# A change to a kernel

A Trainium2 kernel in Tile. Each change is traced through the code before it is run; then its result is given, and at the end why.

## The inputs

From the reference program:

~~~python
D_MODEL = 2048
BATCH = 1
SEQ = 256
DEPTH = 1
CONV_WIDTH = D_MODEL // 2
DW_CONV_SIZE = 31
SG_WIDTH = D_MODEL // 2
SG_CHUNK = 128
SG_GROUPS = 8
SG_GROUP_DIM = SG_WIDTH // SG_GROUPS
N_HEADS = D_MODEL // 128
N_KV_GROUPS = 4
HEADS_PER_GROUP = N_HEADS // N_KV_GROUPS
HEAD_DIM = D_MODEL // 32
CMP_BLOCK = 32
CMP_STRIDE = 16
CMP_HIDDEN = 4 * HEAD_DIM
SLC_BLOCK = 64
SLC_TOP_N = 16
WINDOW = 512
NSA_Q_BLOCK = 64
D_FF = 5632
FFN_CONV_SIZE = 3
A_IN = 2 * CONV_WIDTH
B_IN = 2 * SG_WIDTH
Q_IN = N_HEADS * HEAD_DIM
KV_IN = 6 * N_KV_GROUPS * HEAD_DIM
NSA_GATE_IN = 3 * N_HEADS
MERGE_IN = 3 * D_MODEL
N_IN = A_IN + B_IN + Q_IN + KV_IN + NSA_GATE_IN + MERGE_IN
EPS = 1e-6
NEG = -1e30
FORCE = 1e4
kernel_name = "hybrid_conformer_gmlp_nsa_block"
~~~

The reference program's inputs, by name, type and shape:

~~~text
x: float32 [1, 256, 2048]
norm_mix_pre: float32 [1, 2048]
norm_mix_post: float32 [1, 2048]
norm_ffn_pre: float32 [1, 2048]
norm_ffn_post: float32 [1, 2048]
w_in: float32 [1, 2048, 12848]
conv_a_w: float32 [1, 31, 1024]
conv_a_b: float32 [1, 1024]
ln_a_g: float32 [1, 1024]
ln_a_b: float32 [1, 1024]
w_a_out: float32 [1, 1024, 2048]
ln_b_g: float32 [1, 1024]
ln_b_b: float32 [1, 1024]
sg_w: float32 [1, 8, 128, 128]
sg_b: float32 [1, 8, 128]
w_b_out: float32 [1, 1024, 2048]
cmp_pe_k: float32 [1, 32, 64]
cmp_w1_k: float32 [1, 32, 64, 256]
cmp_w2_k: float32 [1, 256, 64]
cmp_pe_v: float32 [1, 32, 64]
cmp_w1_v: float32 [1, 32, 64, 256]
cmp_w2_v: float32 [1, 256, 64]
w_c_out: float32 [1, 1024, 2048]
w_o: float32 [1, 2048, 2048]
w_up: float32 [1, 2048, 11264]
ffn_conv_w: float32 [1, 3, 11264]
ffn_conv_b: float32 [1, 11264]
w_down: float32 [1, 5632, 2048]
~~~

## The kernel

This version passes the check below. Parts that the changes do not touch are left out, as marked.

~~~python
from collections import deque
from contextlib import ExitStack
import concourse.bass as bass
import concourse.tile as tile
from concourse import mybir
from concourse._compat import with_exitstack
F32 = mybir.dt.float32
R = mybir.dt.float32r
AF = mybir.ActivationFunctionType
ALU = mybir.AluOpType
AX = mybir.AxisListType
PSUM = bass.MemoryType.PSUM
D = 2048
T = 256
KT = 16
FF = 5632
NFT = FF // 128
EPS = 1e-6
# ... lines 19 to 25 stand in the diff
TINY = 1e-30
NEG = -1e30
C_NMP, C_NFP, C_CW, C_CB, C_LG, C_LB, C_PK, C_PV, C_FW, C_FB = 0, 16, 32, 280, 288, 296, 304, 320, 336, 600
N_FP = 688
# ... lines 30 to 36 stand in the diff
    P0 = ctx.enter_context(tc.tile_pool(name="p0", bufs=1))
    PS = ctx.enter_context(tc.tile_pool(name="ps", bufs=4, space=PSUM))
    marks = set()
    PB = {}
    def banks(single, double):
        if PB:
            PB["ctx"].close()
        PB["ctx"] = ctx.enter_context(ExitStack())
        PB["pool"] = PB["ctx"].enter_context(tc.tile_pool(name=f"pb{single}{len(marks)}", bufs=single, space=PSUM))
        PB["double"] = double
    def bank(shape, name):
        return PB["pool"].tile(shape, F32, tag="bg", name=name)
    def two_banks(shape, name):
        return PB["pool"].tile(shape, F32, tag="bg2", bufs=PB["double"], name=name)
    def row(i0, n):
        return bass.AP(tensor=rows.tensor, offset=rows.offset + i0, ap=[[0, 128], [1, n]])
    bg = deque()
    debt = [0.0]
    def pump(ns):
        debt[0] = min(debt[0], 0.0) + ns if not bg else debt[0] + ns
        while bg and debt[0] > 0:
            try:
                debt[0] -= next(bg[0])
            except StopIteration:
                bg.popleft()
    uid = [0]
    behind = []
    def fetch(src, n):
        uid[0] += 1
        raw = P0.tile([128, 1024], F32, tag="wraw", bufs=5, name=f"wraw{uid[0]}")
        fetched[0] = nc.sync.dma_start(raw[:, :n], src).ins
        return raw
    fetched = [None]
    def split2(raw):
        hi = P0.tile([128, 1024], R, tag="whi", bufs=4, name="s" + raw.name)
        lo = P0.tile([128, 1024], R, tag="wlo", bufs=4, name="r" + raw.name)
# ... lines 73 to 79 left out
    def chained():
        order = ExitStack()
        for ins in chain:
            order.enter_context(tc.issue_after(ins))
        return order
    def piece(src, n, into=None):
        raw = fetch(src, n)
        if into:
            hl = into.pop(0)
            hi, lo = hl[:, 0], hl[:, 1]
        else:
            hi = P0.tile([128, 1024], R, tag="whi", bufs=4, name=f"whi{uid[0]}")
            lo = P0.tile([128, 1024], R, tag="wlo", bufs=4, name=f"wlo{uid[0]}")
        with ExitStack() as order:
            if behind:
                for ins in behind.pop(0):
                    order.enter_context(tc.issue_after(ins))
            else:
                order.enter_context(tc.high_priority(offset=int(PR)))
            S.activation(hi[:, :n], raw[:, :n], AF.Copy)
            V.tensor_sub(lo[:, :n], raw[:, :n], hi[:, :n].bitcast(F32))
        return hi, lo
# ... lines 102 to 105 left out
        ps = PS.tile([128, 2, T], F32, tag="acc", name=f"ps{uid[0]}")
# ... lines 107 to 109 left out
        for run in lumps(ps, ws, mov):
            run()
    def lumps(ps, ws, mov, t=None):
        ts = slice(0, T) if t is None else slice(t * 128, t * 128 + 128)
# ... lines 114 to 128 left out
    pe_last = [None]
    def in_line(work, *args):
        with tc.issue_after(pe_last[0]):
            pe_last[0] = work(*args)
    def mm_t(ps, xh, xl, hi, lo, first, last):
        PE.matmul(ps, lhsT=xh, rhs=hi, start=first, stop=False)
        PE.matmul(ps, lhsT=xh, rhs=lo, start=False, stop=False)
        return PE.matmul(ps, lhsT=xl, rhs=hi, start=False, stop=last).ins
    def until(name):
        while name not in marks:
            try:
                debt[0] -= next(bg[0])
            except StopIteration:
                bg.popleft()
# ... lines 143 to 146 left out
    def fsum(ps, dst, scale=1.0, rb=None):
        t1 = T1["pool"].tile([128, T], F32, tag="q", bufs=T1["bufs"], name=f"t1_{uid[0]}")
        with tc.high_priority(offset=int(PR)):
# ... lines 150 to 164 left out
        V.scalar_tensor_tensor(y, t, 1.5, y, op0=ALU.add, op1=ALU.mult)
# ... lines 166 to 170 left out
    P1 = P1c.enter_context(tc.tile_pool(name="p1", bufs=1))
    T1["pool"], T1["bufs"] = P1, 12
    def q1(name, shape=(128, T)):
        return P1.tile(list(shape), F32, tag="q", bufs=12, name=name)
    def s16(pool, shape, dt, name):
        return pool.tile(shape, dt, tag="s16", bufs=1 if pool is P0 else 3, name=name)
    def s8(shape, dt, name):
        return P1.tile(shape, dt, tag="s8", bufs=4, name=name)
# ... lines 179 to 198 left out
    ident = idn
# ... lines 200 to 202 left out
    wp0 = PS.tile([128, 512], F32, tag="acc", name="warm0")
    for i in range(int(NW0)):
        PE.matmul(wp0, lhsT=wz[:, 0:128], rhs=wz, start=True, stop=True)
# ... lines 206 to 210 left out
        return dg, V.tensor_scalar(dg, ident, r, None, op0=ALU.mult).ins
    def norm1(parts, nm, n=1):
        v = PZ.tile([128, n], F32, tag=f"ssv{n}", bufs=4, name="ssv" + nm)
        V.reduce_sum(v, parts, axis=AX.X)
# ... lines 215 to 217 left out
    junk = P0.tile([128, 512], mybir.dt.bfloat16, name="junk")
    hT = P0.tile([128, KT, 2, T], R, tag="hT", name="hT")
# ... lines 220 to 235 left out
    hb = hbr[:, 0:2304].rearrange("p (j c) -> p j c", j=8)
    rb = hbr[:, 2304:2560]
    rh = PZ.tile([128, 2], F32, name="rh")
# ... lines 239 to 263 left out
        with tc.high_priority(offset=int(PR)):
# ... lines 265 to 273 left out
        with tc.high_priority(offset=int(PR)):
# ... lines 275 to 279 left out
    pv = {(cb, t): PS.tile([128, 512], F32, tag="acc", name=f"pv{cb}_{t}") for cb in range(2) for t in range(2)}
    tss = [slice(t * 128, t * 128 + 128) for t in range(2)]
    for k in range(KT):
        for j, cb in ((k, 0), (k, 1)) if k < 14 else ((14, 0), (15, 0)) if k == 15 else ():
# ... lines 284 to 328 left out
        hi, lo = parts[j]
# ... lines 330 to 334 left out
        st = P1.tile([128, 2, 2, 6], F32, name="bst")
# ... lines 336 to 359 left out
        js = (2 * i, 2 * i + 1)
# ... lines 361 to 375 left out
        acc = q1("lnm")
# ... lines 377 to 382 left out
        acc = q1("lnv")
# ... lines 384 to 420 left out
        S.activation(tg, tg, AF.Tanh, scale=0.5)
# ... lines 422 to 550 left out
    pvs = [[PS.tile([128, 304 if b == 0 else 256], F32, tag="acc", name=f"pvs{t}{b}") for b in range(2)]
           for t in range(2)]
    for b, (w, each, a0) in enumerate(((304, 3, 0), (256, 4, KT * 304))):
        for k0 in range(0, KT, each):
# ... lines 555 to 568 left out
    V.tensor_scalar(gsgf, gsgf, 1.0, 0.5, op0=ALU.add, op1=ALU.mult)
# ... lines 570 to 574 left out
    Ct_box = {}
# ... lines 576 to 589 left out
        V.reduce_max(m, e, axis=AX.X)
# ... lines 591 to 595 left out
        V.reduce_sum(m, e, axis=AX.X)
        V.tensor_scalar(m, m, TINY, None, op0=ALU.max)
# ... lines 598 to 609 left out
    def in_turns(work):
        last = None
        for out, lhsT, rhs, start, stop in work:
            with ExitStack() as order:
                if last is not None:
                    order.enter_context(tc.issue_after(last))
                last = PE.matmul(out, lhsT=lhsT, rhs=rhs, start=start, stop=stop, skip_group_check=True).ins
    half = [slice(0, 64), slice(64, 128)]
    class Unit:
        def __init__(self, qt, gg, br):
            self.at = qt, gg, br
            self.nm = f"{qt}{gg}{br}"
# ... lines 622 to 641 left out
        def weights(self):
            qt, gg, br = self.at
            e, m, nk = self.e, self.m, (qt + 1) * 128
            for j in range(4):
                for r in range(2):
                    S.activation(e[r][:, j, 0:nk], e[r][:, j, 0:nk], AF.Exp, bias=m[:, r, j:j + 1],
                                 accum_out=m[:, r, 4 + j:5 + j])
            V.tensor_scalar(m[:, :, 4:8], m[:, :, 4:8], TINY, None, op0=ALU.max)
            V.reciprocal(m[:, :, 4:8], m[:, :, 4:8])
            c0 = 16 * (br + 1) + 8 * gg
            V.tensor_mul(m[:, :, 4:8], m[:, :, 4:8], gsg[:, qt, c0:c0 + 8].rearrange("p (r j) -> p r j", r=2))
            yield 500
            for j in range(4):
                for r in range(2):
                    S.activation(e[r][:, j, 0:nk], e[r][:, j, 0:nk], AF.Copy, scale=m[:, r, 4 + j:5 + j])
                    yield 30
        def values(self, O):
            qt, gg, br = self.at
            e, pt = self.e, self.pt
            for kb in range(qt + 1):
                pp = two_banks([128, 2, 4, 128], f"pp{self.nm}{kb}")
                for r in range(2):
                    for j in range(4):
                        PE.transpose(pp[:, r, j], e[r][:, j, kb * 128:kb * 128 + 128], ident)
                for r in range(2):
                    with ExitStack() as order:
                        if r:
                            order.enter_context(tc.issue_after(a))
                        a = S.activation(pt[r][:, kb], pp[:, r].rearrange("p j t -> p (j t)"), AF.Copy).ins
                yield 200
            if br == 0:
                for j in range(4):
                    PE.matmul(O[:, j], lhsT=vbd[:, gg, j], rhs=pct[qt][:, gg], start=(j == 0), stop=False,
                              skip_group_check=True)
            in_turns([(O[half[r]].rearrange("p j t -> p (j t)"),
                       vsw[:, kb, br * 256 + (2 * gg + r) * 64:br * 256 + (2 * gg + r) * 64 + 64], pt[r][:, kb],
                       False, (br, kb, r) == (1, 0, 0)) for kb in range(qt, -1, -1) for r in (1, 0)])
            yield 200
            if br == 0:
                return
            Ct = Ct_box["t"]
            ch = Ct[:, gg * 4:gg * 4 + 4, 0, qt * 128:qt * 128 + 128]
            cl = Ct[:, gg * 4:gg * 4 + 4, 1, qt * 128:qt * 128 + 128]
            S.activation(ch, O, AF.Copy)
            V.tensor_sub(cl, O, ch.bitcast(F32))
            yield 650
    def attn():
        units = [Unit(qt, gg, br) for qt in range(2) for gg in range(2) for br in range(2)]
        yield from units[0].scores()
        for n, u in enumerate(units):
            if n + 1 < len(units):
                yield from units[n + 1].scores()
            yield from u.weights()
# ... lines 695 to 700 stand in the diff
        Ct_box["t"] = s16(P1, [128, 8, 2, T], R, "Ct")
        Ct_box["ep"] = s16(P1, [128, 2, 2, 4, T], F32, "ep")
        banks(2, 1)
        yield 0
    def single():
        banks(4, 0)
        yield 0
    bg.append(alloc_C())
    bg.append(attn())
    bg.append(single())
    bg.append(mark("C"))
    BUDGET = BG
    mac = s16(P0, [128, 2, D], F32, "mac")
    mix = {}
    def branch(bi, act_of):
        for cb in range(4):
            pg = [PS.tile([128, 512], F32, tag="acc", name=f"pg{bi}{cb}{t}") for t in range(2)]
            for q in range(4):
                hs = granule(wt_g[(bi * 4 + cb) * 4 + q])
                for k in range(4 * q, 4 * q + 4):
                    hi, lo = hs[(k % 4) // 2]
                    c = slice((k % 2) * 512, (k % 2) * 512 + 512)
                    for t in range(2):
                        ts = slice(t * 128, t * 128 + 128)
                        mm_t(pg[t], hT[:, k, 0, ts], hT[:, k, 1, ts], hi[:, c], lo[:, c], k == 0, k == KT - 1)
                if q < 3:
                    pump(BUDGET)
            tgs = {}
            for t in range(2):
                for a in range(2):
                    tgs[t, a] = q1(f"mg{bi}{cb}{t}{a}")
                    with tc.high_priority(offset=int(PR)):
                        S.activation(tgs[t, a], pg[t][:, a * 256:a * 256 + 256], AF.Tanh, scale=rh[:, t:t + 1])
            marks.add("gates")
            pump(BUDGET)
            py = [PS.tile([128, 512], F32, tag="acc", name=f"py{bi}{cb}{t}") for t in range(2)]
            for q in range(2):
# ... lines 738 to 746 stand in the diff
                    c = slice((k % 2) * 512, (k % 2) * 512 + 512)
                    for t in range(2):
                        ts = slice(t * 128, t * 128 + 128)
                        mm_t(py[t], act[:, k, 0, ts], act[:, k, 1, ts], hi[:, c], lo[:, c], k == 0, k == 7)
                if q == 0:
                    pump(BUDGET)
            for t in range(2):
                for a in range(2):
                    cc = slice(cb * 512 + a * 256, cb * 512 + a * 256 + 256)
                    y = mac[:, t, cc] if bi == 0 else tgs[t, a]
                    with tc.high_priority(offset=int(PR)):
                        V.scalar_tensor_tensor(y, tgs[t, a], 1.0, py[t][:, a * 256:a * 256 + 256], op0=ALU.add,
# ... lines 759 to 780 stand in the diff
        G.dma_start(x2[:, t], x[t])
    rw = s8([128, D], F32, "rnmp")
    G.dma_start(rw, row(0, D))
    y1 = s16(P0, [128, 2, D], F32, "y1")
    ss1 = [PZ.tile([128, 4], F32, tag="ss4", bufs=3, name=f"ss1{t}") for t in range(2)]
# ... lines 786 to 792 stand in the diff
        ts = slice(t * 128, t * 128 + 128)
        for i in halves:
            k = 2 * p + i
            last = mm_t(po[cb, t], mh[:, k, ts], ml[:, k, ts], hl[0][:, i * 512:i * 512 + 512],
                        hl[1][:, i * 512:i * 512 + 512], k == 0, k == KT - 1)
        return last
    def done_o(cb, t):
        cc = slice(cb * 512, cb * 512 + 512)
        S.activation(junk, po[cb, t], AF.Square, accum_out=ss1[t][:, cb:cb + 1])
        if cb < 3:
            V.tensor_mul(y1[:, t, cc], po[cb, t], rw[:, cc])
            return
        assert t == 0
        with tc.high_priority():
            r1 = norm1(ss1[t], f"o{t}")
            V.tensor_mul(y1[:, t, cc], po[cb, t], rw[:, cc])
# ... lines 809 to 823 stand in the diff
        tr = PE.transpose(pt, y1[:, t, k * 128:k * 128 + 128], ident)
        w = fps[:, C_NFP + k:C_NFP + k + 1]
        if t == 0 and k < 14:
            order_of(order2)
        fixed(S, S.activation, h2[:, k, 0, ts], pt, AF.Copy, scale=w)
        fixed(V, V.scalar_tensor_tensor, h2[:, k, 1, ts], pt, w, h2[:, k, 0, ts].bitcast(F32), op0=ALU.mult,
              op1=ALU.subtract)
        order2[:] = seq[S] + seq[V]
# ... lines 832 to 848 stand in the diff
    ws2 = [[], []]
    for (cb, p), dst in zip(HELD, into):
        held.append(piece(wo(cb, p), 1024, None if dst is None else [dst]))
        mm_o(cb, 0, p, held[-1])
        if p == 7:
            if cb == 3:
                S.activation(warm, ss1[0][:, 2:3], AF.Sqrt)
            done_o(cb, 0)
    for n, (cb, p) in enumerate(HELD):
        for i in range(2):
            if n == 0 and i == 0:
                pe_last[0] = mm_o(cb, 1, p, held[n], (i,))
            else:
                in_line(mm_o, cb, 1, p, held[n], (i,))
            if (n, i) == (3, 1):
                h2 = P0.tile([128, KT, 2, T], R, tag="hT", name="h2T")
            k = 2 * n + i - 7
            if k == 14:
                order_of(order2)
                fixed(S, S.activation, junk, po[3, 1], AF.Square, accum_out=ss1[1][:, 3:4])
            for k in ([k] if 0 <= k < 14 else [14, 15] if k == 14 else []):
                in_line(enter2, 0, k)
                if k % 4 == 3:
                    up = wf_up[k // 8][:, k // 4 % 2 * 1024:k // 4 % 2 * 1024 + 1024]
                    if k < 15:
                        behind.append(tuple(order2))
                        ws2[k // 8].append(piece(up, 1024))
                    else:
                        raw = fetch(up, 1024)
        if p == 7 and cb == 2:
            done_o(cb, 1)
    pu2 = [PS.tile([128, 2, T], F32, tag="acc", name=f"pu{f}") for f in range(2)]
    def up_hi(f, ks, t):
        ts = slice(t * 128, t * 128 + 128)
        for k in ks:
            ins = PE.matmul(pu2[f][:, :, ts], lhsT=ws2[f][k // 8][0][:, k % 8 * 128:k % 8 * 128 + 128],
# ... lines 885 to 887 left out
    def up_lo(f, ks):
        for k in ks:
            ins = PE.matmul(pu2[f][:, 1], lhsT=ws2[f][k // 8][1][:, k % 8 * 128:k % 8 * 128 + 128],
                            rhs=h2[:, k, 0], start=False, stop=False, skip_group_check=True).ins
        return ins
    def residual(c):
        cc = slice(c * 512, c * 512 + 512)
# ... lines 895 to 898 left out
    fixed(V, V.reduce_sum, v1, ss1[1], axis=AX.X)
    fixed(V, V.tensor_scalar, v1, v1, 1.0 / D, EPS, op0=ALU.mult, op1=ALU.add)
    fixed(S, S.activation, r1, v1, AF.Sqrt)
    hi, lo = (P0.tile([128, 1024], R, tag=tag, bufs=4, name=tag + "last") for tag in ("whi", "wlo"))
# ... lines 903 to 907 left out
    fixed(V, V.scalar_tensor_tensor, r1, t1, 1.5, r1, op0=ALU.add, op1=ALU.mult)
# ... lines 909 to 937 left out
    P2b = P2b_ctx.enter_context(tc.tile_pool(name="p2b", bufs=1))
    T1["pool"], T1["bufs"] = P2b, 2
    rb2 = P2b.tile([128, T], F32, name="rb2")
    def small(name, shape=(128, T), dt=F32):
        return P2b.tile(list(shape), dt, tag="fa", bufs=5, name=name)
    ones2 = small("ones2", (128, 128))
    G.memset(ones2, 1.0)
    raw = [fetch(wf_up[2][:, a:a + 1024], 1024) for a in (0, 1024)]
    hs = []
    for i in range(2):
        hi, lo = (P0.tile([128, 1024], R, tag=tag, bufs=4, name=f"{tag}f2{i}") for tag in ("whi", "wlo"))
# ... lines 949 to 951 left out
    with ExitStack() as order:
        order.enter_context(tc.high_priority())
        for ins in seq[V] + seq[S]:
            order.enter_context(tc.issue_after(ins))
        junk3 = small("junk3", (128, 512), mybir.dt.bfloat16)
        for t in range(2):
            for c in range(4):
                xc = y1[:, t, c * 512:c * 512 + 512]
                if c % 2:
                    V.scalar_tensor_tensor(junk3, xc, 1.0, xc, op0=ALU.mult, op1=ALU.mult,
                                           accum_out=ss2[:, t, c:c + 1])
# ... lines 963 to 965 left out
    pu2.append(PS.tile([128, 2, T], F32, tag="acc", name="pu2"))
    for run in lumps(pu2[2], hs, h2):
# ... lines 968 to 979 left out
    def sums(st, a0, a1, k0, dst, do=loose):
# ... lines 981 to 989 left out
    for i in range(NFT):
        acc = []
        for v in range(2):
            f = 2 * i + v
            with tc.issue_after(pe_last[0]):
                pu = pu2[f] if f < 3 else ftile(wf_up[f], h2)
            s = P2b.tile([128, T], F32, tag="fs", bufs=2, name=f"fs{f}")
            fsum(pu, s, rb=rb2)
            a = small(f"fa{f}")
            w = [fps[:, C_FW + f * 3 + k:C_FW + f * 3 + k + 1] for k in range(3)]
            S.activation(a, s, AF.Identity, bias=fps[:, C_FB + f:C_FB + f + 1], scale=w[2])
            V.scalar_tensor_tensor(a[:, 1:T], s[:, 0:T - 1], w[1], a[:, 1:T], op0=ALU.mult, op1=ALU.add)
            V.scalar_tensor_tensor(a[:, 2:T], s[:, 0:T - 2], w[0], a[:, 2:T], op0=ALU.mult, op1=ALU.add)
            acc.append(a)
        S.activation(acc[0], acc[0], AF.Silu)
        V.tensor_mul(acc[0], acc[0], acc[1])
        ts = H1 if i in [k for k, _ in EARLY] else slice(0, T)
        h, l = g2(i, ts)
        S.activation(h, acc[0][:, ts], AF.Copy)
        V.tensor_sub(l, acc[0][:, ts], h.bitcast(F32))
        for j, (k0, k1) in enumerate(EARLY):
            if i == k0:
                first = acc[0]
            elif i == k1:
                st = P2b.tile([128, 4, 128], F32, tag="st", name=f"st{j}")
                sums(st, first, acc[0], k0, (se[:, 0, j], se[:, 1, j]))
    P2b_ctx.close()
    P2c = ctx.enter_context(tc.tile_pool(name="p2c", bufs=1))
    fin = P0.tile([128, 7168], F32, tag="hT", name="fin")
    res = fin[:, 0:4096].rearrange("p (t n) -> p t n", t=2)
    gain = fin[:, 4096:5120]
    sl = P2c.tile([128, 2, len(LATE), 3, 128], R, name="sl")
    turn = [0]
    def scratch():
        turn[0] ^= 1
        return fin[:, 5120 + 1024 * turn[0]:6144 + 1024 * turn[0]]
    PAIRS = EARLY + LATE
    ss3 = PZ.tile([128, 2, 8], F32, name="ss3")
# ... lines 1028 to 1045 stand in the diff
            main = [PS.tile([128, 512], F32, tag="acc", name=f"pd{p}a{i}") for i in range(4)]
            side = [bank([128, 512], f"pd{p}b{i}") for i in range(4)]
            if not p:
                main, side = side, main
            self.c = [main[0:2], main[2:4]]
            self.p1, self.p5, self.p6, self.p7 = side
            self.begun, self.left = set(), {}
        def mm(self, bank, a, w, last=False):
            first = id(bank) not in self.begun
            self.begun.add(id(bank))
            for j, (x, y) in enumerate(((0, 0), (0, 1), (1, 0))):
                ins = PE.matmul(bank, lhsT=a[x], rhs=w[y], start=first and j == 0, stop=last and j == 2).ins
            return ins
        def plain(self, i):
            hi, lo = weights(wt_dn[self.p, i])
            for n in range(2):
                c = slice(n * 512, n * 512 + 512)
                for t in range(2):
                    in_line(self.mm, self.c[t][n], g2(PLAIN[i], (H1, H2)[t]), (hi[:, c], lo[:, c]),
                            self.p == 0 and i == len(PLAIN) - 1)
        def quad(self, j):
            k0, k1 = PAIRS[j]
            last = j == len(PAIRS) - 1
            b, a = (fetch(wt_dq[self.p, j][:, x:x + 1024], 1024) for x in (0, 1024))
            L, U = slice(0, 512), slice(512, 1024)
            nm = f"q{self.p}_{j}"
            tt = scratch()
            (hb, lb), (ha, la), (ht, lt), (h4, l4) = (ring(nm + x) for x in "bat4")
            high(hb, b)
            fixed(V, V.tensor_sub, tt[:, L], b[:, L], a[:, U])
            fixed(V, V.tensor_sub, a[:, U], a[:, U], a[:, L])
            high(ha, a)
            rest(lb, b, hb)
            fixed(V, V.tensor_sub, tt[:, U], b[:, L], a[:, U])
            high(ht, tt)
            rest(la, a, ha)
            fixed(V, V.tensor_sub, b[:, U], b[:, U], tt[:, U])
            high(h4[:, L], b[:, U])
            rest(lt, tt, ht)
            rest(l4[:, L], b[:, U], h4[:, L])
            src, n = (se, j) if j < len(EARLY) else (sl, j - len(EARLY))
            s1, s2, s4 = ((src[:, 0, n, i], src[:, 1, n, i]) for i in range(3))
            for bank_, act, (h, l), c in (
                    (self.c[0][1], s4, (hb, lb), L), (self.c[0][0], g2(k1, H1), (hb, lb), U),
                    (self.p1, g2(k0, H1), (ha, la), L), (self.p5, s1, (ha, la), U),
                    (self.p7, g2(k0, H2), (ht, lt), L), (self.p6, s2, (ht, lt), U),
                    (self.c[1][0], g2(k1, H2), (h4, l4), L)):
                side = any(bank_ is x for x in (self.p1, self.p5, self.p6, self.p7))
                in_line(self.mm, bank_, act, (h[:, c], l[:, c]), last and side)
# ... lines 1095 to 1097 left out
        def combine(self):
            fixed(S, S.activation, self.at(0, 0), self.p1, AF.Copy)
            fixed(V, V.tensor_add, self.at(1, 0), self.p6, self.at(0, 0))
            fixed(V, V.tensor_add, self.at(0, 1), self.p5, self.at(1, 0))
            fixed(V, V.tensor_add, self.at(1, 1), self.p7, self.at(0, 1))
            fixed(V, V.tensor_add, self.at(1, 0), self.p7, self.at(1, 0))
        def result(self, t, n, do):
            r, col = self.at(t, n), 2 * self.p + n
            do(V, V.tensor_add, r, self.c[t][n], r)
            do(S, S.activation, junk, r, AF.Square, accum_out=ss3[:, t, col:col + 1])
        def result2(self, t, n):
# ... lines 1109 to 1113 left out
            V.scalar_tensor_tensor(junk[:, b], r[:, b], 1.0, r[:, b], op0=ALU.mult, op1=ALU.mult,
                                   accum_out=ss3[:, t, col + 1:col + 2])
        def weigh(self, t, n, do=loose):
            do(V, V.tensor_mul, self.at(t, n), self.at(t, n), gain[:, n * 512:n * 512 + 512])
    def late(j):
        k0, k1 = LATE[j]
# ... lines 1120 to 1125 left out
    first, second = Pair(0), None
# ... lines 1127 to 1140 left out
    for j in range(NQ):
# ... lines 1142 to 1153 left out
        for x in range(0 if j < NQ - 5 else 1 if j < NQ - 1 else KEEP - 4):
            k = NP - KEEP + len(kept)
            into = None
            if j < NQ - 1:
                kt = P2.tile([128, 11, T], R, tag=("gh", "gl")[j % 2], bufs=4, name=f"kept{k}")
                into = kt[:, 0:8].rearrange("p (a b) c -> p a (b c)", a=2)
# ... lines 1160 to 1162 left out
    for t in range(2):
# ... lines 1164 to 1178 left out
        for c in range(4):
            for x, w in ((c * 512, 512),) if c < 3 or t == 0 else ((1536, 256), (1792, 256)):
                cc = slice(x, x + w)
                V.scalar_tensor_tensor(res[:, t, cc], res[:, t, cc], r3, y1[:, t, cc], op0=ALU.mult, op1=ALU.add)
                nc.sync.dma_start(out[t, :, cc], res[:, t, cc])
def _layout(inp):
    import numpy as np
    c = np.ascontiguousarray
    f32 = np.float32
    g = {k: np.asarray(v) for k, v in inp.items()}
    w_in = g["w_in"][0]
    def feat(w, cols):
        k = w.shape[0] // 128
        w = w[:, cols].reshape(k, 128, -1, 128)
        return c(w.transpose(2, 1, 0, 3)).reshape(w.shape[2], 128, k * 128)
    def tok(w, cols):
        k = w.shape[0] // 512
        w = w[:, cols].reshape(k, 4, 128, -1, 512)
        return c(w.transpose(3, 0, 2, 1, 4)).reshape(w.shape[3] * k, 128, 2048)
    def pm(a, n):
        a = a.reshape(-1, n, 128)
        return a.transpose(2, 1, 0).reshape(128, -1)
    ar = np.arange
    a_cols = np.concatenate([np.concatenate([ar(128) + 128 * i, ar(128) + 1024 + 128 * i]) for i in range(8)])
    q_cols = np.concatenate([4096 + ar(64) + 64 * (4 * (2 * gg + r) + j)
                             for gg in range(2) for j in range(4) for r in range(2)])
    kv = 5120
    c_cols = np.concatenate([kv + ar(256), kv + 256 + ar(256), kv + 512 + ar(256), kv + 1024 + ar(256)])
    n_cols = 6656 + (ar(16)[None, :] * 3 + ar(3)[:, None]).reshape(-1)
    vs_cols = np.concatenate([kv + 768 + ar(256), n_cols, kv + 1280 + ar(256)])
    wt_vs = w_in[:, vs_cols].reshape(16, 128, 560).transpose(1, 0, 2)
# ... lines 1210 to 1219 stand in the diff
    w1 = np.stack([halves(g["cmp_w1_k"][0]), halves(g["cmp_w1_v"][0])])
    w1 = w1.reshape(2, 128, 4096)
    w2 = np.stack([g["cmp_w2_k"][0], g["cmp_w2_v"][0]]).reshape(2, 2, 128, 64)
    w2 = w2.transpose(2, 0, 1, 3)
    w2 = np.concatenate([w2, w2], axis=3)
    def paired(a):
        return a[..., up_cols]
    fp = np.concatenate([
        pm(g["norm_mix_pre"][0], 16), pm(g["norm_ffn_pre"][0], 16), pm(g["conv_a_w"][0], 8),
        pm(g["conv_a_b"][0], 8), pm(g["ln_a_g"][0], 8), pm(g["ln_a_b"][0], 8),
        halves(g["cmp_pe_k"][0]), halves(g["cmp_pe_v"][0]),
        pm(paired(g["ffn_conv_w"][0]), 2 * NFT), pm(paired(g["ffn_conv_b"][0]), 2 * NFT)], axis=1)
    rows = np.concatenate([g["norm_mix_post"][0], g["norm_ffn_post"][0], g["ln_b_g"][0], g["ln_b_b"][0],
                           g["sg_b"][0].reshape(-1)])
    dn = g["w_down"][0].reshape(NFT, 128, 2, 2, 512).transpose(2, 0, 3, 1, 4)
    plain = c(dn[:, PLAIN].transpose(0, 1, 3, 2, 4)).reshape(2, len(PLAIN), 128, 1024)
    k0, k1 = [k for k, _ in EARLY + LATE], [k for _, k in EARLY + LATE]
    quads = np.concatenate([dn[:, k1, 1], dn[:, k1, 0], dn[:, k0, 0], dn[:, k0, 1]], axis=3)
    cst = np.zeros((128, K_END), f32)
    p = ar(128)
    cst[:, K_ID:K_ID + 128] = np.eye(128)
    cst[:, K_MK + 128:K_MK + 256] = np.where(p[None, :] <= p[:, None], 0.0, NEG)
    n = ar(16)
    for qt in range(2):
        ok = (16 * n[None, :] + 31 <= qt * 128 + p[:, None]) & (n[None, :] < 15)
        cst[:, K_CA + 16 * qt:K_CA + 16 * qt + 16] = np.where(ok, 0.0, NEG)
        cst[:, K_C1 + 16 * qt:K_C1 + 16 * qt + 16] = ok
    pj, pr = p // 32, (p // 16) % 2
    cst[:, K_BM:K_BM + 128] = np.where(pr[:, None] == (p // 64)[None, :], 0.5, 0.0)
    cst[:, K_RJ:K_RJ + 4] = pj[:, None] == ar(4)[None, :]
    cst[:, K_KM:K_KM + 64] = np.where((p // 64)[:, None] == ((ar(64) // 16) % 2)[None, :], 0.5, 0.0)
    return {
        "x": c(g["x"].reshape(2, 128, D)), "xf": c(g["x"].reshape(T, KT, 128).transpose(2, 1, 0)), "fp": c(fp), "cst": cst, "rows": c(rows),
# ... lines 1253 to 1260 stand in the diff
    import concourse.bacc as bacc
    from concourse.bass_utils import run_bass_kernel_spmd
    lay = _layout(inputs)
    nc = bacc.Bacc("TRN2", target_bir_lowering=False, num_devices=1, dynamic_dma_scratch_size=2048)
    arrays, args = {}, []
    for name, a in lay.items():
        arrays[f"in_{name}_dram"] = a
        args.append(nc.dram_tensor(f"in_{name}_dram", a.shape, mybir.dt.from_np(a.dtype), kind="ExternalInput").ap())
    args.append(nc.dram_tensor("out_0_dram", (2, 128, D), F32, kind="ExternalOutput").ap())
    with tile.TileContext(nc, schedule_with_timeline_sim=True) as tc:
        block(tc, *args)
    r = run_bass_kernel_spmd(nc, [arrays], core_ids=[0])
    return np.asarray(r.results[0]["out_0_dram"]).reshape(1, T, D)
~~~

## The check

Each version is built for the chip and then run in the instruction-level simulator with its race detector on. The run must end, and the outputs must be finite and agree with the reference within bounds. A version can fail by a data race, a semaphore race, a deadlock, NaN or inf, wrong values, a read of memory that it has not written, or a refusal by the build. The simulator fills memory that was never written with NaN and refuses most reads of bytes that still belong to an earlier tile. Tile gives a tile its slot at its first write; tiles of one tag take their slots in the order in which the code first writes them, while other ready work may be reordered; a deadlock over slots is found when the kernel is built.

## Change 1, to the kernel above

~~~diff
--- before.py
+++ after.py
@@ -19,7 +19,12 @@
 EARLY = [(0, 1), (2, 3), (4, 5), (6, 7), (8, 9)]
 LATE = [(11, 12), (13, 14), (15, 16)]
 PLAIN = [*range(22, 33), 10, *range(17, 22), *range(33, NFT)]
-BA, BB, BC, BG = 2100, 2200, 2200, 2500
+BA, BB, BC, BG = 2100, 2200, 2200, 3000
+GQ = [(0, 1), (2, 3), (4, 5), (6, 7)]
+GP = [*range(8, 16)]
+WQ = [(0, 1), (2, 3), (4, 5)]
+WP = [*range(6, 16)]
+ORD = "PPqPqPqPqPPP", "PPPqPqPqPqPP", "PPPPPPqPqPqPP"
 PR = 1000
 NW0, _ = 9, 6
 S1, S2, S3 = 6, 12, 14
@@ -30,7 +35,7 @@
 K_MK, K_CA, K_C1, K_BM, K_KM, K_RJ, K_ID, K_END = 0, 256, 288, 320, 448, 512, 516, 644
 @with_exitstack
 def block(ctx: ExitStack, tc: tile.TileContext, x, xf, fp, cst, rows, sgw, w1, w2, wf_a, wt_bv, wf_bu, wf_c,
-          wt_vs, wf_q, wt_g, wt_p, wt_o, wf_up, wt_dn, wt_dq, out):
+          wt_vs, wf_q, wt_g, wt_p, wt_o, wf_up, wt_dn, wt_dq, gc_k, gc_q, pc_k, o_k, o_q, out):
     nc = tc.nc
     V, S, PE, G = nc.vector, nc.scalar, nc.tensor, nc.gpsimd
     PZ = ctx.enter_context(tc.tile_pool(name="pz", bufs=1))
@@ -695,6 +700,21 @@
             if u.at[2] == 0:
                 O = bank([128, 4, 128], "O" + u.nm)
             yield from u.values(O)
+    sh = P1.tile([128, 2, len(GQ), 3, 128], R, name="sh")
+    def sums_gen():
+        for j, (k0, k1) in enumerate(GQ):
+            a = [q1(f"ga{j}{i}") for i in range(2)]
+            st = P1.tile([128, 3, 128], F32, tag="st", name=f"gst{j}")
+            for i, k in enumerate((k0, k1)):
+                V.tensor_add(a[i], hT[:, k, 0].bitcast(F32), hT[:, k, 1].bitcast(F32))
+            V.tensor_add(st[:, 0], a[0][:, 128:], a[1][:, 128:])
+            V.tensor_sub(st[:, 1], st[:, 0], a[0][:, 0:128])
+            V.tensor_sub(st[:, 2], a[1][:, 0:128], st[:, 1])
+            yield 1300
+            S.activation(sh[:, 0, j], st, AF.Copy)
+            V.tensor_sub(sh[:, 1, j], st, sh[:, 0, j].bitcast(F32))
+            yield 450
+    bg.append(sums_gen())
     for qt in range(2):
         bg.append(cmp_attn(qt))
     def alloc_C():
@@ -738,9 +758,6 @@
                 hs = granule(wt_p[(bi * 4 + cb) * 2 + q])
                 if cb == 0 and q == 0:
                     until("BAC"[bi])
-                    if bi == 2:
-                        mix["h"] = s16(P1, [128, KT, T], R, "mh")
-                        mix["l"] = s16(P1, [128, KT, T], R, "ml")
                 act = act_of()
                 for k in range(4 * q, 4 * q + 4):
                     hi, lo = hs[(k % 4) // 2]
@@ -759,22 +776,203 @@
                                                op1=ALU.mult)
                         if bi:
                             V.tensor_add(mac[:, t, cc], mac[:, t, cc], y)
-            if bi == 2:
-                bg.append(mix_gen(cb))
             pump(BUDGET)
-    def mix_gen(cb):
-        for k in range(4 * cb, 4 * cb + 4):
-            pt = bank([128, T], f"pm{k}")
-            for t in range(2):
-                PE.transpose(pt[:, t * 128:t * 128 + 128], mac[:, t, k * 128:k * 128 + 128], ident)
-            S.activation(mix["h"][:, k], pt, AF.Copy, scale=0.5)
-            V.scalar_tensor_tensor(mix["l"][:, k], pt, 0.5, mix["h"][:, k].bitcast(F32), op0=ALU.mult,
-                                   op1=ALU.subtract)
-            yield 500
+    seq = {}
+    def fixed(eng, op, *args, **kw):
+        with ExitStack() as order:
+            order.enter_context(tc.high_priority())
+            for ins in seq.get(eng, ()):
+                order.enter_context(tc.issue_after(ins))
+            seq[eng] = [op(*args, **kw).ins]
+    def order_of(last):
+        seq[V] = seq[S] = list(last)
+    def high(hi, x):
+        fixed(S, S.activation, hi, x, AF.Copy)
+    def rest(lo, x, hi):
+        fixed(V, V.tensor_sub, lo, x, hi.bitcast(F32))
+    def weights(src, into=None):
+        raw = fetch(src, 1024)
+        hi, lo = (into[:, 0], into[:, 1]) if into is not None else ring(raw.name)
+        high(hi, raw)
+        rest(lo, raw, hi)
+        return hi, lo
+    def ring(name):
+        return [P0.tile([128, 1024], R, tag=tag, bufs=4, name=f"{tag}{name}") for tag in ("whi", "wlo")]
     branch(0, lambda: Bt_box["t"])
     branch(1, lambda: At)
     until("A")
-    branch(2, lambda: Ct_box["t"])
+    until("C")
+    order_of(())
+    pe_last[0] = None
+    hooks, slot = [], [0]
+    def later(slots, *work):
+        hooks.extend((slot[0] + slots, w) for w in work)
+    def passed(n):
+        slot[0] += n
+        while hooks and hooks[0][0] <= slot[0]:
+            hooks.pop(0)[1]()
+    def lined(work, *args):
+        if pe_last[0] is None:
+            pe_last[0] = work(*args)
+        else:
+            in_line(work, *args)
+    tt_box = s8([128, 2, 1024], F32, "ttg")
+    rg = s8([128, 2, 2, 512], F32, "rg")
+    four = s8([128, 4, 512], R, "four")
+    class Seven:
+        def __init__(self, nm, act, main, side, k_src, q_src):
+            self.nm, self.act, self.side = nm, act, side
+            self.k_src, self.q_src = k_src, q_src
+            main = [main([128, 512], f"{nm}a{i}") for i in range(4)]
+            self.c = [main[0:2], main[2:4]]
+            self.p = None
+            self.begun = set()
+            self.nq = 0
+        def mm(self, bank_, a, w, last=False):
+            first = id(bank_) not in self.begun
+            self.begun.add(id(bank_))
+            for j, (x, y) in enumerate(((0, 0), (0, 1), (1, 0))):
+                ins = PE.matmul(bank_, lhsT=a[x], rhs=w[y], start=first and j == 0, stop=last and j == 2).ins
+            return ins
+        def plain(self, i, k, last):
+            hi, lo = weights(self.k_src[i])
+            for n in range(2):
+                c = slice(n * 512, n * 512 + 512)
+                for t in range(2):
+                    lined(self.mm, self.c[t][n], self.act(k, HH[t]), (hi[:, c], lo[:, c]), last)
+            passed(1)
+        def quad(self, j, k0, k1, sums, last):
+            if self.p is None:
+                self.p = [self.side([128, 512], f"{self.nm}b{i}") for i in range(4)]
+            p1, p5, p6, p7 = self.p
+            b, a = (fetch(self.q_src[j][:, x:x + 1024], 1024) for x in (0, 1024))
+            L, U = slice(0, 512), slice(512, 1024)
+            nm = f"{self.nm}q{j}"
+            self.nq += 1
+            tt = tt_box[:, self.nq % 2]
+            h4, l4 = four[:, self.nq % 2 * 2], four[:, self.nq % 2 * 2 + 1]
+            (hb, lb), (ha, la), (ht, lt) = (ring(nm + x) for x in "bat")
+            high(hb, b)
+            fixed(V, V.tensor_sub, tt[:, L], b[:, L], a[:, U])
+            fixed(V, V.tensor_sub, a[:, U], a[:, U], a[:, L])
+            high(ha, a)
+            rest(lb, b, hb)
+            fixed(V, V.tensor_sub, tt[:, U], b[:, L], a[:, U])
+            high(ht, tt)
+            rest(la, a, ha)
+            fixed(V, V.tensor_sub, b[:, U], b[:, U], tt[:, U])
+            high(h4, b[:, U])
+            rest(lt, tt, ht)
+            rest(l4, b[:, U], h4)
+            s1, s2, s4, s3 = sums
+            for bank_, act, (h, l), c in (
+                    (self.c[0][1], s4, (hb, lb), L), (self.c[0][0], self.act(k1, HH[0]), (hb, lb), U),
+                    (p1, self.act(k0, HH[0]), (ha, la), L), (p5, s1, (ha, la), U),
+                    (p7, s3, (ht, lt), L), (p6, s2, (ht, lt), U),
+                    (self.c[1][0], self.act(k1, HH[1]), (h4, l4), slice(0, 512))):
+                lined(self.mm, bank_, act, (h[:, c], l[:, c]), last and any(bank_ is x for x in self.p))
+            passed(3)
+        def combine(self):
+            p1, p5, p6, p7 = self.p
+            fixed(S, S.activation, rg[:, 0, 0], p1, AF.Copy)
+            fixed(V, V.tensor_add, rg[:, 1, 0], p6, rg[:, 0, 0])
+            fixed(V, V.tensor_add, rg[:, 0, 1], p5, rg[:, 1, 0])
+            fixed(V, V.tensor_add, rg[:, 1, 1], p7, rg[:, 0, 1])
+            fixed(V, V.tensor_add, rg[:, 1, 0], p7, rg[:, 1, 0])
+        def result(self, t, n):
+            fixed(V, V.tensor_add, rg[:, t, n], self.c[t][n], rg[:, t, n])
+        def run(self, order, ks, pairs=(), sums=None, between=None):
+            ks, pairs, ni, nj = list(ks), list(pairs), 0, 0
+            end = len(order) - len(order.rstrip("P"))
+            for x in order:
+                if x == "P":
+                    self.plain(ni, ks[ni], ni == len(ks) - 1)
+                    ni += 1
+                else:
+                    self.quad(nj, *pairs[nj], sums[nj], nj == len(pairs) - 1)
+                    nj += 1
+                    if nj == len(pairs):
+                        later(min(3, end), self.combine)
+                if between:
+                    between(ni + 2 * nj)
+            assert ni == len(ks) and nj == len(pairs)
+    HH = (slice(0, 128), slice(128, T))
+    def acc(shape, name):
+        return PS.tile(shape, F32, tag="acc", name=name)
+    def h_of(k, ts):
+        return hT[:, k, 0, ts], hT[:, k, 1, ts]
+    def c_of(k, ts):
+        return Ct_box["t"][:, k, 0, ts], Ct_box["t"][:, k, 1, ts]
+    def m_of(k, ts):
+        return mix["h"][:, k, ts], mix["l"][:, k, ts]
+    for j, (k0, k1) in enumerate(GQ):
+        a0, st = q1(f"s3a{j}"), q1(f"s3s{j}", (128, 128))
+        fixed(V, V.tensor_add, a0, hT[:, k0, 0].bitcast(F32), hT[:, k0, 1].bitcast(F32))
+        fixed(V, V.tensor_sub, st, a0[:, HH[0]], a0[:, HH[1]])
+        fixed(S, S.activation, hT[:, k0, 0, HH[1]], st, AF.Copy)
+        fixed(V, V.tensor_sub, hT[:, k0, 1, HH[1]], st, hT[:, k0, 0, HH[1]].bitcast(F32))
+    mix["h"] = s16(P1, [128, KT, T], R, "mh")
+    mix["l"] = s16(P1, [128, KT, T], R, "ml")
+    def gate(prod, t, n):
+        prod.result(t, n)
+        fixed(S, S.activation, rg[:, t, n], rg[:, t, n], AF.Tanh, scale=rh[:, t:t + 1])
+    def merge(prod, p, t, n):
+        cc = slice(p * 1024 + n * 512, p * 1024 + n * 512 + 512)
+        fixed(V, V.scalar_tensor_tensor, rg[:, t, n], rg[:, t, n], 1.0, prod.c[t][n], op0=ALU.add, op1=ALU.mult)
+        fixed(V, V.tensor_add, mac[:, t, cc], mac[:, t, cc], rg[:, t, n])
+    def turn(j, where):
+        pt = where([128, 2, T], f"pm{j}")
+        for i in range(2):
+            for t in range(2):
+                lined(lambda: PE.transpose(pt[:, i, t * 128:t * 128 + 128],
+                                           mac[:, t, (2 * j + i) * 128:(2 * j + i) * 128 + 128], ident).ins)
+        return pt
+    def settle(j, pt):
+        ks = slice(2 * j, 2 * j + 2)
+        fixed(S, S.activation, mix["h"][:, ks], pt, AF.Copy, scale=0.5)
+        fixed(V, V.scalar_tensor_tensor, mix["l"][:, ks], pt, 0.5, mix["h"][:, ks].bitcast(F32), op0=ALU.mult,
+              op1=ALU.subtract)
+    def turns(js, where, slots):
+        for j in js:
+            later(slots, lambda j=j, pt=turn(j, where): settle(j, pt))
+    def four_sums(j, k0, tail):
+        s3 = P1.tile([128, 2, 128], R, tag="q", bufs=12, name=f"ws3{j}")
+        a = tt_box[:, j % 2, 0:512].rearrange("p (k t) -> p k t", k=2)
+        st = tt_box[:, j % 2, 512:1024].rearrange("p (s t) -> p s t", s=4)
+        fixed(V, V.tensor_add, a, mix["h"][:, k0:k0 + 2].bitcast(F32), mix["l"][:, k0:k0 + 2].bitcast(F32))
+        fixed(V, V.tensor_add, st[:, 0], a[:, 0, HH[1]], a[:, 1, HH[1]])
+        fixed(V, V.tensor_sub, st[:, 1], st[:, 0], a[:, 0, HH[0]])
+        fixed(V, V.tensor_sub, st[:, 2], a[:, 1, HH[0]], st[:, 1])
+        fixed(S, S.activation, sh[:, 0, j], st[:, 0:3], AF.Copy)
+        fixed(V, V.tensor_sub, st[:, 3], a[:, 0, HH[0]], a[:, 0, HH[1]])
+        fixed(S, S.activation, s3[:, 0], st[:, 3], AF.Copy)
+        fixed(V, V.tensor_sub, sh[:, 1, j], st[:, 0:3], sh[:, 0, j].bitcast(F32))
+        fixed(V, V.tensor_sub, s3[:, 1], st[:, 3], s3[:, 0].bitcast(F32))
+        tail[j] = (s3[:, 0], s3[:, 1])
+    def three(j):
+        return [(sh[:, 0, j, i], sh[:, 1, j, i]) for i in range(3)]
+    g_sums = [three(j) + [h_of(k0, HH[1])] for j, (k0, _) in enumerate(GQ)]
+    for p in range(2):
+        gates = Seven(f"g{p}", h_of, bank, acc, gc_k[p], gc_q[p])
+        gates.run(ORD[p], GP, GQ, g_sums)
+        passed(0)
+        later(3, *[lambda t=t, n=n, a=gates: gate(a, t, n) for n in range(2) for t in range(2)])
+        outs = Seven(f"o{p}", c_of, acc, None, pc_k[p], None)
+        outs.run("P" * 8, range(8), between=(lambda i: turns((2 * i - 8, 2 * i - 7), bank, 3) if i in (4, 5) else None)
+              if p else None)
+        later(3, *[lambda t=t, n=n, a=outs, p=p: merge(a, p, t, n) for n in range(2) for t in range(2)])
+    W3 = {}
+    w_sums = {}
+    def w_between(i):
+        if i == 3:
+            turns((4, 5, 6, 7), acc, 1)
+        if i == 4:
+            for j, (k0, _) in enumerate(WQ):
+                four_sums(j, k0, W3)
+                w_sums[j] = three(j) + [W3[j]]
+    passed(0)
+    W = Seven("w", m_of, bank, acc, o_k, o_q)
+    W.run(ORD[2], WP, WQ, w_sums, w_between)
     mh, ml = mix["h"], mix["l"]
     x2 = s16(P1, [128, 2, D], F32, "x2")
     for t in range(2):
@@ -786,7 +984,7 @@
     ss2 = PZ.tile([128, 2, 4], F32, tag="ss8", name="ss2")
     po = {}
     def wo(cb, p):
-        return wt_o[cb * 4 + p // 2][:, (p % 2) * 1024:(p % 2) * 1024 + 1024]
+        return wt_o[cb * 4 - 8 + p // 2][:, (p % 2) * 1024:(p % 2) * 1024 + 1024]
     def mm_o(cb, t, p, hl, halves=(0, 1)):
         if p == 0 and 0 in halves:
             po[cb, t] = PS.tile([128, 512], F32, tag="acc", name=f"po{cb}_{t}")
@@ -809,15 +1007,6 @@
             for c in range(4):
                 cc = slice(c * 512, c * 512 + 512)
                 V.scalar_tensor_tensor(y1[:, t, cc], y1[:, t, cc], r1, x2[:, t, cc], op0=ALU.mult, op1=ALU.add)
-    seq = {}
-    def fixed(eng, op, *args, **kw):
-        with ExitStack() as order:
-            order.enter_context(tc.high_priority())
-            for ins in seq.get(eng, ()):
-                order.enter_context(tc.issue_after(ins))
-            seq[eng] = [op(*args, **kw).ins]
-    def order_of(last):
-        seq[V] = seq[S] = list(last)
     def enter2(t, k):
         pt = bank([128, 128], f"ptf{t}{k}")
         ts = slice(t * 128, t * 128 + 128)
@@ -832,17 +1021,19 @@
         return tr.ins
     order2 = []
     HELD = [(2, 5), (2, 6), (2, 7)] + [(3, p) for p in range(8)]
-    for cb in range(3):
-        for p in range(8):
-            if (cb, p) in HELD:
-                continue
-            hl = piece(wo(cb, p), 1024)
-            for t in range(2):
-                mm_o(cb, t, p, hl)
-            pump(1e6)
-        if cb < 2:
-            for t in range(2):
-                done_o(cb, t)
+    def first_o(t, n):
+        cc = slice(n * 512, n * 512 + 512)
+        W.result(t, n)
+        fixed(S, S.activation, junk, rg[:, t, n], AF.Square, accum_out=ss1[t][:, n:n + 1])
+        fixed(V, V.tensor_mul, y1[:, t, cc], rg[:, t, n], rw[:, cc])
+    for p in range(5):
+        hl = weights(wo(2, p))
+        for t in range(2):
+            in_line(mm_o, 2, t, p, hl)
+        if p == 2:
+            for n in range(2):
+                for t in range(2):
+                    first_o(t, n)
     h2k = P0.tile([128, 4, 2, 1024], R, tag="hT", name="h2k")
     into = [h2k[:, i] for i in range(4)] + [None] * 4 + [s8([128, 2, 1024], R, f"kept{i}") for i in range(3)]
     held = []
@@ -1028,18 +1219,6 @@
     G.memset(ss3, 0.0)
     nc.sync.dma_start(gain, row(2048, 1024))
     order_of(())
-    def high(hi, x):
-        fixed(S, S.activation, hi, x, AF.Copy)
-    def rest(lo, x, hi):
-        fixed(V, V.tensor_sub, lo, x, hi.bitcast(F32))
-    def weights(src, into=None):
-        raw = fetch(src, 1024)
-        hi, lo = (into[:, 0], into[:, 1]) if into is not None else ring(raw.name)
-        high(hi, raw)
-        rest(lo, raw, hi)
-        return hi, lo
-    def ring(name):
-        return [P0.tile([128, 1024], R, tag=tag, bufs=4, name=f"{tag}{name}") for tag in ("whi", "wlo")]
     class Pair:
         def __init__(self, p):
             self.p = p
@@ -1210,10 +1389,18 @@
     wt_vs = np.concatenate([wt_vs[:, :, 0:304].reshape(128, -1), wt_vs[:, :, 304:].reshape(128, -1)], axis=1)
     up_cols = np.concatenate([np.concatenate([ar(128) + 128 * i, FF + ar(128) + 128 * i]) for i in range(NFT)])
     c_rows = q_cols - 4096
-    wt_p = np.concatenate([tok(w, slice(None)) for w in
-                           (g["w_b_out"][0], g["w_a_out"][0], g["w_c_out"][0][c_rows])])
+    wt_p = np.concatenate([tok(w, slice(None)) for w in (g["w_b_out"][0], g["w_a_out"][0])])
     m0 = 6704
-    g_cols = np.concatenate([m0 + 2048 + ar(2048), m0 + ar(2048), m0 + 4096 + ar(2048)])
+    g_cols = np.concatenate([m0 + 2048 + ar(2048), m0 + ar(2048)])
+    def paired_cols(w, plain, pairs):
+        w = w.reshape(w.shape[0] // 128, 128, -1, 2, 512).transpose(2, 0, 3, 1, 4)
+        k0, k1 = [k for k, _ in pairs], [k for _, k in pairs]
+        one = c(w[:, plain].transpose(0, 1, 3, 2, 4)).reshape(w.shape[0], len(plain), 128, 1024)
+        two = np.concatenate([w[:, k1, 1], w[:, k1, 0], w[:, k0, 0], w[:, k0, 1]], axis=3) if pairs else None
+        return one, two
+    gc_k, gc_q = paired_cols(w_in[:, m0 + 4096:m0 + 6144], GP, GQ)
+    pc_k, _ = paired_cols(g["w_c_out"][0][c_rows], [*range(8)], [])
+    o_k, o_q = (a[0] for a in paired_cols(g["w_o"][0][:, 0:1024], WP, WQ))
     def halves(a):
         a = a.reshape(16, 2, 64, *a.shape[2:])
         return c(a.swapaxes(0, 1).swapaxes(1, 2)).reshape(128, 16, *a.shape[3:])
@@ -1253,8 +1440,8 @@
         "sgw": c(g["sg_w"][0].transpose(2, 0, 1)), "w1": w1, "w2": w2,
         "wf_a": feat(w_in, a_cols), "wt_bv": c(w_in[:, 3072:4096].reshape(KT, 128, 1024)), "wf_bu": feat(w_in, slice(2048, 3072)),
         "wf_c": feat(w_in, c_cols), "wt_vs": wt_vs, "wf_q": feat(w_in, q_cols), "wt_g": tok(w_in, g_cols),
-        "wt_p": wt_p, "wt_o": tok(g["w_o"][0], slice(None)), "wf_up": feat(g["w_up"][0], up_cols),
-        "wt_dn": plain, "wt_dq": quads,
+        "wt_p": wt_p, "wt_o": tok(g["w_o"][0], slice(1024, 2048)), "wf_up": feat(g["w_up"][0], up_cols),
+        "wt_dn": plain, "wt_dq": quads, "gc_k": gc_k, "gc_q": c(gc_q), "pc_k": pc_k, "o_k": c(o_k), "o_q": c(o_q),
     }
 def kernel(**inputs):
     import numpy as np
~~~

### Trace

1. The diff by hunk.
 - Constants: `BG` 3000; new `GQ`, `GP`, `WQ`, `WP`, `ORD`.
 - Signature: five new DRAM inputs.
 - `sh` (P1, 2·4·3·128·4 = 12288 B) and `sums_gen`, with tag "st" in P1 and tag "q".
 - `branch`: the `bi == 2` allocation of `mh`/`ml` and `mix_gen` go.
 - `fixed`, `order_of`, `high`, `rest`, `weights`, `ring` move up.
 - New: `hooks`/`slot`, three s8 tiles (`ttg`, `rg`, `four`), `Seven`, `gate`, `merge`, `turn`, `settle`, `four_sums`, and the runs of `gates`, `outs`, `W`.
 - `wo` is re-indexed by −8; `first_o` and a loop over p in range(5) replace the loop over cb.
 - Duplicate helpers are removed; the host layout is split.

2. Host shapes. `wt_o` is now `slice(1024, 2048)`: 2 column blocks × 4 = 8 granules. `wo(2, 0)` gives 8−8+0 = 0 and `wo(3, 7)` gives 12−8+3 = 7, both in range. `gc_k` is (2, 8, 128, 1024) and `gc_q` is (2, 4, 128, 2048). `o_k` and `o_q` take `a[0]` of a width-1024 split, so 10 and 3 entries. `ORD[0]` has 8 P and 4 q, matching `GP` and `GQ`; `ORD[2]` "PPPPPPqPqPqPP" has 6+1+1+2 = 10 P and 3 q, matching `WP` and `WQ`. The asserts hold.

3. Does the in-place rewrite of `hT[:, k0, :, HH[1]]` hurt a reader? `sums_gen` sits in `bg` before the mark, and `until("C")` drains it first. Branches 0 and 1 are traced earlier. Afterwards `GP` reads k 8..15, and a quad reads k0 only at `HH[0]`, or as `h_of(k0, HH[1])`, which is meant to be s3. Nothing reads the lost values.

4. PSUM slots. `single()` leaves `bank` with 4 slots; `acc` has 4. Gates p=0 take 4 of `bank`, and at the first quad 4 of `acc`. `combine` is queued by `later(min(3, end), ...)` with end = 3, and the three closing P trips run it, so p1..p7 are read before `outs` allocates from `acc`. For p=1 end = 2, and two P trips run it. `gate` is queued 3 slots after and runs at the third `outs` trip, which frees the `bank` tiles. The `pm0`..`pm3` turns come at i = 4 and 5, after that. No slot cycle shows.

5. s8 has 4 slots: `ttg`, `rg`, `four`, then `rw`. `kept0..2` come at HELD entries 8 to 10, after `first_o` has read `rg` for the last time and W has finished with `ttg` and `four`. Earlier s8 users are in lines left out. s16 in P1 has 3: `Ct`, `mh`, `ml`, where `At` and `ep` precede and are finished by `until("C")` and branch 1; `x2` follows once `Ct` has been read by `outs`. The SBUF total cannot be formed from the printed lines.

6. Who writes each slice of `mix["h"]`, and when? Only `settle(j, pt)`, on `ks = slice(2 * j, 2 * j + 2)`. In `outs` for p=1 the hook is `turns((2 * i - 8, 2 * i - 7), bank, 3) if i in (4, 5)`. At i=4, j = 0, 1; at i=5, j = 2, 3. With s the slot at the start of that run, the settles are due at s+7 and s+8 and both run in the eight trips. So when `outs` ends, k = 0..7 are written and k = 8..15 are not.

7. The rest comes from `w_between`: `if i == 3: turns((4, 5, 6, 7), acc, 1)`. When is it called? `run` does `self.plain(ni, ks[ni], ...)`, then `ni += 1`, then `between(ni + 2 * nj)`. So i = 3 is reached after the third plain has been traced. The merges of p=1 are due 3 slots after `outs`, so the third `passed(1)` runs them just before that. The turns are therefore correctly ordered against `mac`.

8. Is the act of the third plain ready? `WP = [*range(6, 16)]`, so the trips are:
 - trip 1: k = 6, slice of j = 3, written;
 - trip 2: k = 7, j = 3, written;
 - trip 3: k = 8, j = 4, whose transposes are traced only after this trip.
 Trip 3 runs `lined(self.mm, self.c[t][n], self.act(k, HH[t]), ...)` with `m_of`, that is `mix["h"][:, 8, ts], mix["l"][:, 8, ts]` as `lhsT`. No instruction before it in the code writes those columns.

9. Could a dependency order this read behind the later settle? The code gives program order, so the read of slice 8 precedes its write. `settle(4)` comes later as a write after a read, and moreover its transposes are chained with `issue_after` on the PE after trip 3. Its input, `mac` columns 1024 to 1151, is not even merged until trip 3 has been traced. No schedule can supply the data.

10. Trip 4 repeats it: `turns(..., 1)` queues the settles one slot ahead, and `plain(3, 9, ...)` issues its matmuls on k = 9 (j = 4) before its own `passed(1)` runs `settle(4)`. So k = 9 is read unwritten too. Trip 5, k = 10 (j = 5), comes after all four settles and is sound. `four_sums` at i = 4 reads k 0..5, all written.

11. What do those bytes hold? `mh` and `ml` take slots of tag "s16" that earlier tiles used, and their slice 8 was not written under the new name. The check refuses most reads of bytes that still belong to an earlier tile.

12. Remaining places. `settle` writes two k from a [128, 2, T] tile, 2048 B, exactly one bank. `result` reads one PSUM operand with one SBUF operand, and `merge` likewise, so the two-PSUM-input hazard on VectorE is absent. `turn` is later rebound by `turn = [0]`, but every call to `turns` comes earlier. `sums` for W is filled at i = 4, before the first quad.

13. Weighing: the certain fault is the read of `mix["h"][:, 8]` and `mix["l"][:, 8]` in the third plain of `W.run`, with k = 9 after it. It holds on every schedule. A build refusal for space is only possible, since the total is not visible, and no slot cycle was found. The forecast is a read of data not yet written under that tile.

Verdict before the run: it reads memory that it has not written, or goes out of bounds (chance of passing: 4 in 100).

### Result

The version read memory that it had not written, or went out of bounds.

~~~text
RuntimeError: Attempt to read data for sbuf tensor mh_6034 (id: 877) accessed memory that's potentially conflicting with
  - ep_4592 (line 181, id: 695)
~~~

## Trying a fix

Steps 8 and 10 found it: `mh_6034` is `mix["h"]`, whose columns for k = 8, then 9, are read in trips 3 and 4 before `settle(4)`; the bytes still belong to `ep_4592`. `WP` must give the first four trips k below 8, so the late blocks belong in `WQ`.

~~~diff
--- before.py
+++ after.py
@@ -23,6 +23,6 @@
 GQ = [(0, 1), (2, 3), (4, 5), (6, 7)]
 GP = [*range(8, 16)]
-WQ = [(0, 1), (2, 3), (4, 5)]
-WP = [*range(6, 16)]
+WQ = [(10, 11), (12, 13), (14, 15)]
+WP = [*range(10)]
 ORD = "PPqPqPqPqPPP", "PPPqPqPqPqPP", "PPPPPPqPqPqPP"
 PR = 1000
~~~

Trips 1 to 4 now read k = 0..3, settled during `outs`. The four late settles run in trip 4's `passed(1)`, before `four_sums` reads k = 10..15 and before any plain reads k = 8 or 9. The host layout indexes by the same two lists, and the counts stay 10 and 3, so tiles and slots are unchanged. The remaining risk is a fault in the part after `W.run` that the refused read hid. Chance of passing: 85 in 100.

The patched version passed the check.

The pass confirms that the new lists cure the fault: same hooks, same order string, three pairs kept. It does not prove them on a chip, where the patched version was not run. What it gives up is slack: `four_sums` now reads blocks settled just before it, where k = 0..5 were settled in `outs`. "The late blocks belong in `WQ`" is too strong: "`WP` must give the first four trips k below 8" needs two more such k, so one late pair in `WQ` would do.

## Why change 1 failed

The rule is the check's own: most reads may not touch bytes that still belong to an earlier tile. Before the change `mix_gen` was queued for all four column blocks before the first `mm_o` was traced, and the `pump(1e6)` after the trip for p = 0 emptied the queue, so no k above 1 could be read ahead of its writer. That k = 0 and 1 were also written in time follows from that version's pass, since the budgets in the left-out lines cannot be recounted. The change lets the reader start with half of the slices written.

On a chip, by the code, the matmuls would take leftover `ep` bytes as `lhsT` and give wrong sums (not run).

The trace in hindsight. The forecast was right. Steps 6 to 8 decided it: the slices settled by the end of `outs`, k = 0..7, set against the trip order 6, 7, 8. Recounted and holding: settles due at s+7 and s+8, ten P and three q in `ORD[2]`, `sh` 12288 B.

In the patched version k = 8 and k = 9 are the last two plains, well after the settles in trip 4. Step 5 leaned on left-out lines for the earlier s8 users and could form no SBUF total; that the simulator reached this read shows that the build accepted space and slots. Step 11 left open which tile's bytes lay there; the message says `ep` for `mh` and does not name `ml`. One range in step 9 is short: `mac` columns 1024 to 1151 are the input for k = 8 alone, and `settle(4)`, which also covers k = 9, takes 1024 to 1279. The conclusion of the step is not affected.

To carry over. When a software-pipelined loop consumes slices that deferred hooks produce, list for each trip the slice read and the trip whose hook writes it; here a callback after trip 3 with a one-slot delay makes the data usable only after the hooks of trip 4 have run, that is, by the callback after trip 4 and by the matmuls from trip 5 on.
